# A change to a kernel

A Trainium2 kernel in Tile. Each change is traced through the code before it is run; then its result is given, and at the end why.

## The inputs

From the reference program:

~~~python
D_MODEL = 1024
BATCH = 1
SEQ = 1024
DEPTH = 1
DEC_BATCH = 8
DEC_SEQ = 8
PAST_LEN = 8192
PAGE_SIZE = 128
D_FF = 2816
POOL_WINDOWS = (2, 4, 8, 16)
N_POOL_GROUPS = 4
POOL_WIDTH = D_MODEL
POOL_GROUP = POOL_WIDTH // N_POOL_GROUPS
POOL_HIST = 16 - 1
SSD_EXPAND = 2
D_INNER = SSD_EXPAND * D_MODEL
SSD_HEAD_DIM = 64
N_SSD_HEADS = D_INNER // SSD_HEAD_DIM
N_SSD_GROUPS = 4
HEADS_PER_GROUP = N_SSD_HEADS // N_SSD_GROUPS
D_STATE = 128
CONV_WIDTH = 4
BC_DIM = N_SSD_GROUPS * D_STATE
CONV_DIM = D_INNER + 2 * BC_DIM
CHUNK = 128
N_BRANCHES = 2
IN_PROJ_DIM = POOL_WIDTH + D_INNER + CONV_DIM + N_SSD_HEADS + N_BRANCHES * D_MODEL
EPS = 1e-6
kernel_name = 'hybrid_pool_ssd_macaron_step'
~~~

The reference program's inputs, by name, type and shape:

~~~text
x_prompt: float32 [1, 1024, 1024]
x_sample: float32 [8, 8, 1024]
state_pool: float32 [1, 8, 15, 1024]
state_conv: float32 [1, 8, 3, 3072]
state_ssm: float32 [1, 8, 32, 64, 128]
norm_ffn1: float32 [1, 1024]
ffn1_w_in: float32 [1, 1024, 5632]
ffn1_w_out: float32 [1, 2816, 1024]
norm_mix: float32 [1, 1024]
w_in: float32 [1, 1024, 8224]
pool_w_group: float32 [1, 4, 256, 256]
pool_scale: float32 [1, 1024]
pool_w_out: float32 [1, 1024, 1024]
conv_w: float32 [1, 4, 3072]
conv_b: float32 [1, 3072]
dt_bias: float32 [1, 32]
a_log: float32 [1, 32]
d_skip: float32 [1, 32]
ssd_norm: float32 [1, 2048]
ssd_w_out: float32 [1, 2048, 1024]
w_o: float32 [1, 1024, 1024]
norm_ffn2: float32 [1, 1024]
ffn2_w_in: float32 [1, 1024, 5632]
ffn2_w_out: float32 [1, 2816, 1024]
norm_final: float32 [1024]
~~~

## The kernel

This version passes the check below. Parts that the changes do not touch are left out, as marked.

~~~python
from contextlib import ExitStack
import concourse.bass as bass
import concourse.tile as tile
from concourse import mybir
from concourse.masks import make_identity
from concourse._compat import with_exitstack
F32 = mybir.dt.float32
F32R = mybir.dt.float32r
I32 = mybir.dt.int32
AF = mybir.ActivationFunctionType
ALU = mybir.AluOpType
P = 128
D = 1024
KD = D // P
FF = 2816
NFF = FF // P
SEQ = 1024
NB, NT = 8, 8
NS = NB * NT
EPS = 1e-6
HIST = 15
CH = 128
NH, NG, HPG, HD, DS = 32, 4, 8, 64, 128
CONVD = 3072
OFF_U, OFF_Z, OFF_X, OFF_B, OFF_C = 0, 1024, 3072, 5120, 5632
OFF_DT, OFF_G0, OFF_G1 = 6144, 6176, 7200
HALVES = (0, 1)
NTOK = (512, 576)
PIECES = (((0, 512),), ((0, 288), (288, 576)), ((0, 256),), ((256, 576),))
HALF_OF = (0, 1, 1, 1)
NPAIR = (256, 288)
N_ACT, N_PAIR, N_BIG, N_PD = 42, 8, 3, 4
N_RAW, N_W = 6, 3
N_FX, N_S, N_PDF = 17, 4, 6
N_PLAIN, N_APART = (3, 2), 1
N_GATE = (6, 4)
PRODUCTS = (("1", 0), ("2", 1), ("6", 0), ("5", 2), ("7", 0), ("3", 2), ("4", 0))
N_FP = 4
STEP = (5.0, 3.8)
STEP_S = 1.0
POST, RIPE = 1.0, 3.0
GP = (1.5, 1.2)
HN_AT, HN_PACE, HN_R = 3.0, 3.0, 2.0
MP = 2.0
R_WAIT0 = 3.5
R_WAIT = 0.5
F_Y = 0.5
X1_AT = 4.0
T_AT, T_PACE = 2.0, 1.5
TURN_AT, CONST_AT = 60.0, 40.0
HP, HP_ST, HP_EV, HP_SC = 40, 0, 60, 80
SETS = (((0,), (1, 2), (3,)), ((0, 1), (2,), (3,)))
N_LEAD = (3, 1)
PART_AT, PART_W, PART_PACE = 20.0, 6.0, 3.0
NKK, NQ, NA = NFF // 2, 272, 32
# ... lines 56 to 61 left out
IN_PAIRS = "457"
RES2 = {2: (0, (4, 5, 6, 7)), 3: (0, (0, 1, 2, 3)), 4: (1, (0, 1, 2, 3)), 5: (1, (4, 5, 6, 7))}
X_AT, X_PACE, X_LAG, X_LAG_END = 2.0, 1.6, 6, 4
RES_PACE = 3.0
SUM_PACE = 1.5
# ... lines 67 to 76 left out
):
    nc = tc.nc
    V, S, T, G = nc.vector, nc.scalar, nc.tensor, nc.gpsimd
    dma = nc.sync.dma_start
    cp = ctx.enter_context(tc.tile_pool(name="const", bufs=1))
    sp = ctx.enter_context(tc.tile_pool(name="work", bufs=2))
    dp = ctx.enter_context(tc.tile_pool(name="dram", bufs=1, space=bass.MemoryType.DRAM))
    uid = [0]
    def nm(s):
        uid[0] += 1
        return f"{s}_{uid[0]}"
    def act(shape=(P, 576), dt=F32, name="a"):
        return sp.tile(list(shape), dt, tag="act", bufs=N_ACT, name=nm(name))
    def pair(n, name="hl"):
        t = sp.tile([P, 2, 576], F32R, tag="pair", bufs=N_PAIR, name=nm(name))
        return t[:, 0, :n], t[:, 1, :n], t
    stage = {}
    def open_stage(name, npd):
        st = ExitStack()
        stage["p"] = st.enter_context(tc.tile_pool(name=name, bufs=2))
        stage["ps"] = st.enter_context(tc.tile_pool(name=name + "_psum", bufs=8, space=bass.MemoryType.PSUM))
        stage["npd"], stage["name"] = npd, name
        return st
    def big(dt=F32, name="b"):
        return stage["p"].tile([P, 4, 576], dt, tag="big", bufs=N_BIG, name=nm(name))
    def small(shape, name="s", bufs=2, dt=F32, pool=None):
        return (pool or stage["p"]).tile(list(shape), dt, tag=name, bufs=bufs, name=nm(name))
    def fx(dt=F32, name="x"):
        if stage["name"] == "mix":
            return act((P, 576), dt, name)
        return stage["p"].tile([P, 592], dt, tag="fx", bufs=N_FX, name=nm(name))
    def psum(tag="ps", name="ps"):
        npd = stage["npd"]
        return stage["ps"].tile([P, 512], F32, tag=tag, bufs=npd if tag == "pd" else 8 - npd, name=nm(name))
# ... lines 111 to 113 left out
        def __init__(self, gen, delay):
            self.gen, self.due, self.done = gen, pe[0] + delay, False
        def step(self):
            try:
                self.due = pe[0] + (next(self.gen) or 0.0)
            except StopIteration:
                self.done = True
                chains.remove(self)
    def start(gen, delay=0.0):
        c = Chain(gen, delay)
        chains.append(c)
        return c
    def later(delay, fn):
        def g():
            fn()
            return
            yield
        return start(g(), delay)
    def hold_back(d):
        for c in chains:
            c.due += d
    def finish(c):
        while not c.done:
            c.step()
    def tick():
        while chains:
            c = min(chains, key=lambda q: q.due)
            if c.due > pe[0]:
                return
            c.step()
    def mm(out, lhsT, rhs, start=True, stop=True, free=False):
        T.matmul(out, lhsT, rhs, start=start, stop=stop, skip_group_check=free)
        pe[0] += max(out.free_size(), 64) / 2400.0 * (1 if rhs.dtype == F32R else 4)
    def tr(out, in_, idn):
        T.transpose(out, in_, idn)
        pe[0] += 0.107
    def const(shape, src, name):
        t = cp.tile(list(shape), F32, tag=name, name=name)
        nc.scalar.dma_start(t, src)
        return t
    ident = cp.tile([P, P], F32, tag="ident", name="ident")
    make_identity(nc, ident)
    ones = cp.tile([P, P], F32, tag="ones", name="ones")
    G.memset(ones, 1.0)
    mhalf = cp.tile([P, 8], F32, tag="mhalf", name="mhalf")
    G.memset(mhalf, -0.5)
    rows = []
    def row_vec(src1d, n):
        rows.append((src1d, n))
        return sum(r[1] for r in rows[:-1])
# ... lines 164 to 174 left out
    cols = cp.tile([P, nr], F32, tag="cols", name="cols")
    def load_cols(lo_, hi_):
        rt = act((P, P), name="rows")
        at = 0
        for src, n in rows:
            if lo_ <= at < hi_:
                (dma if lo_ else nc.scalar.dma_start)(rt[at - lo_ : at - lo_ + n, :], src.rearrange("(k p) -> k p", p=P))
            at += n
        yield 8
        pt = psum("ps", "prow")
        tr(pt[:, : hi_ - lo_], rt[: hi_ - lo_, :], ident[: hi_ - lo_, : hi_ - lo_])
        V.tensor_copy(cols[:, lo_:hi_], pt[:, : hi_ - lo_])
    tri = cp.tile([P, P], F32, tag="tri", name="tri")
    strict = cp.tile([P, P], F32, tag="strict", name="strict")
    tri_s = cp.tile([NS, NS], F32, tag="tri_s", name="tri_s")
    strict_s = cp.tile([NS, NS], F32, tag="strict_s", name="strict_s")
    bsel = cp.tile([NS, NB], F32, tag="bsel", name="bsel")
    bsel3 = cp.tile([96, 4], F32, tag="bsel3", name="bsel3")
    invcnt = cp.tile([P, 16], F32, tag="invcnt", name="invcnt")
    dtb = cp.tile([NH, 1], F32, tag="dtb", name="dtb")
    Abc = cp.tile([P, NH], F32, tag="Abc", name="Abc")
    Dcol = cp.tile([P, 16], F32, tag="Dcol", name="Dcol")
    hp = [0]
    late = []
    def load_consts():
        yield from load_cols(nr0, nr1)
        yield from load_cols(nr1, nr)
        for t, src in ((tri, c_tri), (strict, c_strict), (tri_s, c_tri_s), (strict_s, c_strict_s), (bsel, c_bsel),
                       (invcnt, c_invcnt.partition_broadcast(P)), (dtb, dt_bias[0].rearrange("(h o) -> h o", o=1)),
# ... lines 204 to 206 left out
        dsk = d_skip[0].rearrange("(q h) -> h q", h=2)
        for hh in range(2):
            hold(Dcol[hh * HD :], late[1][hh * HD : hh * HD + 1, 0, :1])
            dma(Dcol[hh * HD : (hh + 1) * HD, :], dsk[hh].partition_broadcast(HD))
        for i in range(3):
            hold(bsel3[i * 32 :], late[1][i * 32 : i * 32 + 1, 0, :1])
# ... lines 213 to 216 left out
    xspill = [[dp.tile([P, NTOK[h]], F32, tag=f"xs{h}_{m}", name=f"xspill{h}_{m}") for m in range(KD)] for h in HALVES]
    accd = [[dp.tile([P, NTOK[h]], F32, tag=f"ac{h}_{m}", name=f"accd{h}_{m}") for m in range(KD)] for h in HALVES]
    acs_d = [dp.tile([4, NH, CH], F32, tag=f"acsd{h}", name=f"acsd{h}") for h in HALVES]
    eac_d = [dp.tile([4, NH, CH], F32, tag=f"eacd{h}", name=f"eacd{h}") for h in HALVES]
    acs_sd = dp.tile([NH, NS], F32, tag="acssd", name="acssd")
    cd_sd = dp.tile([NH, NB], F32, tag="cdsd", name="cdsd")
    dtd_sd = dp.tile([NS, NH], F32, tag="dtdsd", name="dtdsd")
    def spill(name, n):
        return [[dp.tile([P, NTOK[h]], F32, tag=f"{name}{h}_{k}", name=f"{name}{h}_{k}") for k in range(n)] for h in HALVES]
    convd, zd, gd, dhd, dld = (spill(*a) for a in (("cv", 24), ("zd", 16), ("gd", 16), ("dh", KD), ("dl", KD)))
    xnd = [dp.tile([P, NTOK[0]], F32, tag=f"xn{k}", name=f"xnd{k}") for k in range(KD)]
    dtp = [dp.tile([P, 576], F32, tag=f"dtp{h}", name=f"dtp{h}") for h in HALVES]
    ahead = {}
    def hold(t, src):
        G.tensor_copy(t[:1, :1], src)
    def load_w(w, k0, nk, c0, ncol=P, behind=None, keep=False):
        if (k0, c0) in ahead:
            return ahead.pop((k0, c0))
        if (w.tensor.name, k0, c0) in parted:
            nth[0] += 1
            out = []
            for t, src in zip(("wh", "wl"), parted[w.tensor.name, k0, c0]):
                if nth[0] % 2:
                    o = sp.tile([P, 4 * P], F32, tag="wraw", bufs=N_RAW, name=nm(t)).bitcast(F32R)
                else:
                    o = sp.tile([P, 4 * P], F32R, tag=t, bufs=N_W, name=nm(t))
# ... lines 243 to 246 left out
        raw, wh, wl = (sp.tile([P, 4 * P], d, tag=t, bufs=n, name=nm(t))[:, : nk * ncol]
# ... lines 248 to 252 left out
        with tc.high_priority(hp[0]):
            S.activation(wh, raw, AF.Copy)
            V.tensor_tensor(wl, raw, wh.bitcast(F32), op=ALU.subtract)
        if keep:
            to = [dp.tile([P, nk * P], F32, tag=nm("part"), name=nm("part")) for _ in range(2)]
# ... lines 258 to 262 left out
    def part(w, chunks, wait=PART_W, pace=PART_PACE):
        for k0, nk, c0 in chunks:
            t = fx(name="pr")[:, : nk * P]
            dma(t.rearrange("p (k c) -> p k c", c=P),
                w[k0 * P : (k0 + nk) * P, c0 : c0 + P].rearrange("(k p) c -> p k c", p=P))
            yield wait
            a = fx(F32R, "ph")[:, : nk * P]
            split(t, a, t.bitcast(F32R))
            yield 2.0
            to = [dp.tile([P, nk * P], F32, tag=nm("part"), name=nm("part")) for _ in range(2)]
            dma(to[0], a.bitcast(F32))
            dma(to[1], t)
            parted[w.tensor.name, k0, c0] = to
            yield max(pace - 2.0, 0.5)
    def products(out, Wh, Wl, kk, cs, xs, k, nk):
        for ps_, (W, lo_) in enumerate(((Wh, False), (Wh, True), (Wl, False))):
            for (h, fh, fl), pts in zip(xs, out):
                X = (fl if lo_ else fh)[k]
                for pt, (a, b) in zip(pts, PIECES[h]):
                    mm(pt[:, : b - a], W[:, kk, cs], X[:, a:b],
                       start=(k == 0 and ps_ == 0), stop=(k == nk - 1 and ps_ == 2))
    def banks(xs, tag, name):
        return [[psum(tag, name) for _ in PIECES[x[0]]] for x in xs]
    def dense(w, rk0, nk, c0, xs, tag="pd", name="pd", keep=False):
        out = banks(xs, tag, name)
        for kb in range(0, nk, 4):
            n4 = min(4, nk - kb)
            wh, wl = load_w(w, rk0 + kb, n4, c0, keep=keep and xs[0][0] == 0)
            for kk in range(n4):
                products(out, wh, wl, kk, slice(0, P), xs, kb + kk, nk)
                tick()
        return out
    def dense2(w, rk0, c0, xs, tags=("pd", "pd"), name="pd"):
        wh, wl = load_w(w, rk0, 2, c0, 2 * P)
        for j in range(2):
            out = banks(xs, tags[j], name)
            for k in range(2):
                products(out, wh, wl, k, slice(j * P, (j + 1) * P), xs, k, 2)
            yield out
            tick()
    def split(src, hi, lo, scale=1.0):
        S.activation(hi, src, AF.Identity, scale=scale)
        if isinstance(scale, float) and scale == 1.0:
            V.tensor_tensor(lo, src, hi.bitcast(F32), op=ALU.subtract)
        else:
            V.scalar_tensor_tensor(lo, src, scale, hi.bitcast(F32), op0=ALU.mult, op1=ALU.subtract)
    def rsqrt(r, ss):
        G.tensor_tensor(r, ss, mhalf[: ss.shape[0], : ss.shape[1]], op=ALU.pow)
    def along(out, r, i, n=P):
        tr(out, r[:n, i : i + 1].broadcast_to([n, P]), ident[:n, :n])
    def rstd(tiles, h, count, out, pace=1.0):
        N = NTOK[h]
        nch = 4 + h
        s = act((P, N), name="ssq")
        for i, x in enumerate(tiles):
            if i == 0:
                S.activation(s, x, AF.Square)
            else:
                q = act((P, N), name="sq")
                S.activation(q, x, AF.Square)
                V.tensor_tensor(s, s, q, op=ALU.add)
            if i % 2:
                yield pace
        yield 2.0 * max(pace, 0.75)
        pt = psum("ps", "pss")
        for c in range(nch):
            n = P if c < 4 else NS
            mm(pt[:n, c : c + 1], s[:, c * P : c * P + n], ones[:, 0:1])
        sm = small((P, 3, 5), "rsm", 2, pool=sp)
        v = sm[:, 2, :nch]
        if h == 1:
            G.memset(sm[:, 2, 4:5], 1.0)
        V.tensor_scalar(sm[:, 2, :4], pt[:, :4], 1.0 / count, EPS, op0=ALU.mult, op1=ALU.add)
        if h == 1:
            V.tensor_scalar(sm[:NS, 2, 4:5], pt[:NS, 4:5], 1.0 / count, EPS, op0=ALU.mult, op1=ALU.add)
        rsqrt(sm[:, 0, :nch], v)
        yield R_WAIT0
        r = act((P, N), name="r")
        pr = psum("ps", "prb")
        for c in range(4):
            along(pr[:, c * P : (c + 1) * P], sm[:, 0], c)
        S.copy(r[:, :512], pr)
        if h == 1:
            along(pt[:, 64:128], sm[:, 0], 4, NS)
            S.copy(r[:, 512:], pt[:, 64:128])
        yield R_WAIT
        out.append(r)
        yield 1.5
    def scaled(out, pts, h, r):
        for pt, (a, b) in zip(pts, PIECES[h]):
            V.tensor_tensor(out[:, a:b], pt[:, : b - a], r[:, a:b], op=ALU.mult)
    def func(out, pts, h, f, scale=1.0):
        for pt, (a, b) in zip(pts, PIECES[h]):
            S.activation(out[:, a:b], pt[:, : b - a], f, scale=scale)
    def wino_weights(w, ka, kb, nk, ca, cb, raws=None):
        if raws is None:
            raws = wino_raw(w, ka, kb, nk, ca, cb)
        a11, a12, a21, a22 = raws
        def add(a, b, op, name):
            t = stage["p"].tile([P, 4 * P], F32, tag="wsum", bufs=N_S, name=nm(name))[:, : nk * P]
            with tc.high_priority(hp[0]):
                G.tensor_tensor(t, a, b, op=op)
            return t
        def parts(a):
            wh, wl = (sp.tile([P, 4 * P], F32R, tag=t, bufs=N_W, name=nm(t))[:, : nk * P] for t in ("wh", "wl"))
            with tc.high_priority(hp[0]):
                S.activation(wh, a, AF.Copy)
                V.tensor_tensor(wl, a, wh.bitcast(F32), op=ALU.subtract)
            return wh.rearrange("p (k c) -> p k c", c=P), wl.rearrange("p (k c) -> p k c", c=P)
        yield parts(a11)
        yield parts(a12)
        s1 = add(a21, a22, ALU.add, "s1")
        s2 = add(s1, a11, ALU.subtract, "s2")
        yield parts(s2)
        yield parts(s1)
        s3 = add(a11, a21, ALU.subtract, "s3")
        yield parts(s3)
        s4 = add(a12, s2, ALU.subtract, "s4")
        yield parts(s4)
        yield parts(a22)
    def wino_raw(w, ka, kb, nk, ca, cb):
        out = []
        for k0, c0 in ((ka, ca), (kb, ca), (ka, cb), (kb, cb)):
            raw = sp.tile([P, 4 * P], F32, tag="wraw", bufs=N_RAW, name=nm("wraw"))[:, : nk * P]
            dma(raw.rearrange("p (k c) -> p k c", c=P), w[k0 * P : (k0 + nk) * P, c0 : c0 + P].rearrange("(k p) c -> p k c", p=P))
            out.append(raw)
        return out
    def wino(weights, nk, xs, after, beside=True):
        banks = [[None] * 3 for _ in xs]
        for (p, b), (wh, wl) in zip(PRODUCTS, weights):
            for i, (h, X) in enumerate(xs):
# ... lines 394 to 412 left out
                tick()
    def combine(h, xn, hi, lo, hl, X, pace):
        n = NPAIR[h]
        f, s_ = slice(0, n), slice(n, 2 * n)
# ... lines 417 to 420 left out
        def sub(out, a, b):
            G.tensor_tensor(out, a, b, op=ALU.subtract)
        def put(src, p, a=None, b=None):
            both = None
            if a is None:
                t = act((P, 576), F32R, "X")
                a, b = t[:, f], t[:, s_]
                both = t[:, : 2 * n].rearrange("p (a b) -> p a b", a=2)
            S.activation(a, src, AF.Copy)
            V.tensor_tensor(b, src, a.bitcast(F32), op=ALU.subtract)
            X[p].append((a, b) if h else both)
        for i in range(4):
# ... lines 433 to 437 left out
            put(a[:, s_], "5")
            yield pace
            sub(a[:, f], t2, a[:, f])
            sub(b[:, f], b[:, f], t2)
            put(a[:, f], "7")
            yield pace
        yield None
        for i in range(4):
            put(xn[4 + i][:, f], "4", hi[i][:, s_], lo[i][:, s_])
            if h == 0:
                X["4"][i] = hl[i][:, :, s_]
            yield pace
    def ffn_in(wi, ff, xs):
        out = {}
        def after0(p, i, bk):
            A, B, C = bk
# ... lines 454 to 460 left out
            def halves(o, x):
                G.tensor_tensor(o, x[:, f], x[:, s_], op=ALU.add)
# ... lines 463 to 486 left out
        def after(p, i, bk):
# ... lines 488 to 491 left out
            A, B, C = (b[:, :n] if b is not None else None for b in bk)
# ... lines 493 to 507 left out
                V.tensor_tensor(o["t5"], A, o["t5"], op=ALU.add)
            elif p == "3":
                V.tensor_tensor(g2, C, o["t2"], op=ALU.add)
                S.activation(g2, g2, AF.Silu)
            else:
                V.tensor_tensor(g1, g1, A, op=ALU.mult)
                G.tensor_tensor(g2, g2, o["t5"], op=ALU.mult)
                produced(ff, h, o["g"])
        wino(wino_weights(wi, 0, 4, 4, ff * P, FF + ff * P), 4, xs, after)
    def ffn_in_plain(wi, ff, x):
        h = x[0]
        g = fx(name="g")
        pg, pu = banks([x], "pd", "pg")[0], banks([x], "pd", "pu")[0]
        for kb in (0, 4):
            ws = [load_w(wi, kb, 4, c0 + ff * P) for c0 in (0, FF)]
            for kk in range(4):
                for pts, (wh, wl) in zip((pg, pu), ws):
                    products([pts], wh, wl, kk, slice(0, P), [x], kb + kk, KD)
                    tick()
        func(g, pg, h, AF.Silu)
        for pt, (a, b) in zip(pu, PIECES[h]):
            V.tensor_tensor(g[:, a:b], g[:, a:b], pt[:, : b - a], op=ALU.mult)
        dma(hdram[h][ff], g[:, : NTOK[h]])
        produced(ff, h, g, True)
    made, summing = {}, []
    def produced(ff, h, g, spilled=False):
        made[ff, h] = None if spilled else g
        kk, odd = divmod(ff, 2)
        if odd:
            if h == 1:
                dma(xq["5"][kk], g[:, NA : NA + 2 * NQ])
        elif h == 0:
            dma(xq["2"][kk][:, :512], g[:, :512])
        else:
            dma(xq["2"][kk][:, 512 : 512 + NA], g[:, :NA])
        if odd and all((2 * kk + i, q) in made for i in range(2) for q in HALVES):
            summing.append(start(sums(kk), SUM_PACE))
    def sums(kk):
        t = {}
        for i in range(2):
            for h in HALVES:
                g = made.pop((2 * kk + i, h))
                if g is None:
                    g = fx(name="gr")
                    dma(g[:, : NTOK[h]], hdram[h][2 * kk + i])
                    yield 2.0
                t[i, h] = g
        late_ = []
        e0, e1, o0, o1 = t[0, 0], t[0, 1], t[1, 0], t[1, 1]
        a, s, b0, b1, n = slice(0, 512), slice(512, 512 + NA), slice(NA, NA + 512), slice(NA + 512, 2 * NA + 512), 2 * NQ
        def both(p, out, x0, x1, y, op):
            G.tensor_tensor(out[:, a], x0[:, a], y[:, b0], op=op)
            G.tensor_tensor(out[:, s], x1[:, :NA], y[:, b1], op=op)
            late_.append((xq[p][kk], out[:, :n]))
        def keep():
            while len(late_) > 1:
                dma(*late_.pop(0))
        both("7", fx(name="s7"), o0, o1, o1, ALU.add)
        yield SUM_PACE
        G.tensor_tensor(o0[:, a], o0[:, a], e0[:, a], op=ALU.subtract)
        G.tensor_tensor(o0[:, s], o1[:, :NA], e1[:, :NA], op=ALU.subtract)
        late_.append((xq["4"][kk], o0[:, :n]))
        yield SUM_PACE
        keep()
        both("6", fx(name="s6"), e0, e1, e1, ALU.add)
        yield SUM_PACE
        keep()
        both("1", fx(name="s1"), e0, e1, o1, ALU.add)
        yield SUM_PACE
        keep()
        G.tensor_tensor(e1[:, NA : NA + n], e1[:, NA : NA + n], o1[:, NA : NA + n], op=ALU.subtract)
        late_.append((xq["3"][kk], e1[:, NA : NA + n]))
        yield SUM_PACE
        keep()
        yield SUM_PACE
        dma(*late_.pop(0))
    def operands(prep, plain):
        X, behind = [{}, {}], []
        for h in HALVES:
            finish(prep[h][0])
            x = prep[h][1][0]
            gen = combine(h, x[3], x[1], x[2], x[4], X[h], T_PACE)
            def first(gen):
                for p in gen:
                    if p is None:
                        return
                    yield p
            c = start(first(gen), T_AT)
            plain(x[:3])
            behind.append(start(rest(c, gen)))
        for c in behind:
            finish(c)
        return X
    def ffn(wi, wo, prep, after, half=None, side=None):
        def plain(x):
            for ff in range(N_PLAIN[x[0]]):
                ffn_in_plain(wi, ff, x)
        X = operands(prep, plain)
# ... lines 606 to 614 left out
        if side:
            finish(side)
        second(wo, after, half)
    def second_weights(wo, p, kp, n2, m0):
        raws = []
        for x, y in BLOCKS2[p]:
            raw = sp.tile([P, 4 * P], F32, tag="wraw", bufs=N_RAW, name=nm("wraw"))[:, : n2 * 2 * P]
# ... lines 622 to 625 left out
        with tc.high_priority(hp[0]):
            if len(raws) > 1:
                s = stage["p"].tile([P, 4 * P], F32, tag="wsum", bufs=N_S, name=nm("ws"))[:, : n2 * 2 * P]
                G.tensor_tensor(s, raws[0], raws[1], op=ALU.subtract if p in MINUS2 else ALU.add)
            else:
                s = raws[0]
            nth[0] += len(raws) == 1
            if len(raws) > 1 or nth[0] % 5 < 3:
                wh, wl = (sp.tile([P, 4 * P], F32R, tag=t, bufs=N_W, name=nm(t))[:, : n2 * 2 * P] for t in ("wh", "wl"))
            else:
                wh, wl = (stage["p"].tile([P, 4 * P], F32R, tag="wsum", bufs=N_S, name=nm(t))[:, : n2 * 2 * P] for t in ("wh", "wl"))
            S.activation(wh, s, AF.Copy)
            V.tensor_tensor(wl, s, wh.bitcast(F32), op=ALU.subtract)
        return [t.rearrange("p (k c) -> p k c", c=2 * P) for t in (wh, wl)]
    def second(wo, after, half):
        X, C, touched = {p: [] for p in ORDER2}, {}, set()
        n = 2 * NQ
        def fetch_x(p, kks, pace, lag=X_LAG):
            loaded = []
            def part_x(t, a):
                S.activation(a[:, :n], t[:, :n], AF.Identity)
                V.tensor_tensor(t[:, :n].bitcast(F32R), t[:, :n], a[:, :n].bitcast(F32), op=ALU.subtract)
                X[p].append((a, t.bitcast(F32R)))
            for kk in kks:
                if p in IN_PAIRS and kk < N_PAIR:
                    a, t, _ = pair(576, "hp")
                    t = t.bitcast(F32)
                else:
                    t, a = act((P, 576), F32, "hr"), act((P, 576), F32R, "hh")
                dma(t[:, :n], xq[p][kk])
                loaded.append((t, a))
                if len(loaded) > lag:
                    part_x(*loaded.pop(0))
                yield pace
            while loaded:
                part_x(*loaded.pop(0))
                yield pace
        def residual(h, ms):
            loaded = []
            for m in ms + (None,):
                if m is not None:
# ... lines 667 to 670 left out
                    if len(loaded) < 2:
                        continue
                m_, t = loaded.pop(0)
                o = C[m_, h][:, : NTOK[h]]
                V.tensor_tensor(o, o, t, op=ALU.add)
                yield RES_PACE
        def add(pt, m, side, c, sign):
# ... lines 678 to 684 left out
            for h, at, of, w in to:
# ... lines 686 to 691 left out
                V.scalar_tensor_tensor(o, pt[:, of : of + w], 0.5 * sign, o, op0=ALU.mult, op1=ALU.add)
        finish(start(fetch_x(ORDER2[0], range(NKK - 1), 0.0)))
        ahead = []
        for at, p in enumerate(ORDER2):
            if at + 1 < len(ORDER2):
                last = at + 2 == len(ORDER2)
                ahead.append(start(fetch_x(ORDER2[at + 1], range(NKK), *((1.4, X_LAG_END) if last else (X_PACE, X_LAG))),
                                   15.0 if last else X_AT if at else 6.0))
            if at in RES2:
                res = start(residual(*RES2[at]), 3.0)
            for m0 in (0, 2):
                pts = [[psum("ps" if j and m0 and at < 5 else "pd", "po") for _ in range(2)] for j in range(2)]
                kps = [(kp,) for kp in range(0, NKK, 2)]
                if at >= 5:
                    kps = [kps[0] + kps[1]] + kps[2:-2] + [kps[-2] + kps[-1]]
                for run in kps:
                    W2 = [(kp, min(2, NKK - kp), second_weights(wo, p, kp, min(2, NKK - kp), m0)) for kp in run]
                    for j in range(2):
                        for kp, n2, W in W2:
                            for k in range(n2):
                                while len(X[p]) <= kp + k:
                                    ahead[at - 1].step()
                                xh, xl = X[p][kp + k]
                                for i, (w, x) in enumerate(((0, xh), (0, xl), (1, xh))):
                                    for c in range(2):
                                        mm(pts[j][c][:, :NQ], W[w][:, k, j * P : (j + 1) * P], x[:, c * NQ : (c + 1) * NQ],
                                           start=kp + k == 0 and i == 0, stop=kp + k == NKK - 1 and i == 2)
                                tick()
                    if at == 0 and m0 == 0 and run[0] == 2:
                        while summing:
                            finish(summing.pop())
                        finish(start(fetch_x(p, range(NKK - 1, NKK), 0.0)))
                with tc.high_priority(HP_EV):
                    for j in range(2):
                        for c in range(2):
                            for y, side, sign in INTO2[p]:
                                add(pts[j][c], 4 * y + m0 + j, side, c, sign)
            if at in RES2:
                finish(res)
            if p == "7":
                after(0, [C[m, 0] for m in range(KD)])
            if p == "3" and half:
                half(1, [C[m, 1] for m in range(KD)])
        after(1, [C[m, 1] for m in range(KD)])
    def rest(c, gen):
        finish(c)
        yield from gen
    xq = {p: [dp.tile([P, 2 * NQ], F32, tag=f"xq{p}_{k}", name=f"xq{p}_{k}") for k in range(NKK)] for p in ORDER2}
    hdram = [[dp.tile([P, NTOK[h]], F32, tag=f"hd{h}_{k}", name=f"hd{h}_{k}") for k in range(NFF)] for h in HALVES]
    def blocks_of(h):
        bl = [(x_prompt[0, (4 * h + i) * P : (4 * h + i + 1) * P, :], i * P, P) for i in range(4)]
        if h == 1:
            bl.append((x_sample.rearrange("b t d -> (b t) d"), 512, NS))
        return bl
    def load_x(h, out):
        N = NTOK[h]
# ... lines 748 to 782 left out
        for k in range(KD):
# ... lines 784 to 791 left out
            if h == 1:
                ps_ = pq[:, k * NS : (k + 1) * NS]
                S.activation(x[:, 512:N], ps_, AF.Copy, scale=g)
                V.tensor_scalar_mul(a[:, 512:N], ps_, g)
            (G if k % 2 else V).tensor_tensor(b[:, :N], x[:, :N], a[:, :N].bitcast(F32), op=ALU.subtract)
            hi[k], lo[k], xn[k], hl[k] = a, b, x, both
            yield 0.9
# ... lines 799 to 814 left out
    def norm_parts(xt, h, gi, out, pace=1.0, away=None, pace_r=None):
        N = NTOK[h]
        rr = []
        yield from rstd([t[:, :N] for t in xt], h, D, rr, pace_r or pace)
        hi, lo, xn, hl = [], [], [], []
        for k in range(KD):
            x = fx(name="xn") if k >= 4 and not away else act((P, 576), name="xn")
            a, b, both = (act((P, 576), F32R, "hi"), act((P, 576), F32R, "lo"), None) if h else pair(576)
            V.scalar_tensor_tensor(x[:, :N], xt[k][:, :N], cols[:, gi + k : gi + k + 1], rr[0], op0=ALU.mult, op1=ALU.mult)
            split(x[:, :N], a[:, :N], b[:, :N])
            hi.append(a)
            lo.append(b)
            xn.append(x)
            hl.append(both)
            yield pace
            if away:
                dma(away[k], x[:, :N])
# ... lines 832 to 834 left out
    def after1(h, xt):
# ... lines 836 to 838 left out
        def away():
            for m in range(KD):
                dma(xspill[h][m], xt[m][:, : NTOK[h]])
                yield 2.0
        start(away(), 5.0)
        if h == 1:
            finish(prep1m[0][0])
            _, hi, lo, _, hl = prep1m[0][1][0]
            xn = [fx(name="xn") if k >= 4 else act((P, 576), name="xn") for k in range(KD)]
# ... lines 848 to 851 left out
    def mix_dt(h, xs):
        N = NTOK[h]
# ... lines 854 to 857 left out
        for pt, (a, b) in zip(pd, PIECES[h]):
            S.activation(dfm[:, a:b], pt[:NH, : b - a], AF.Identity, bias=dtb)
        def chain():
            yield 8
# ... lines 862 to 926 left out
    uhist = cp.tile([P, KD, HIST], F32, tag="uhist", name="uhist")
    chist = cp.tile([P, 24, 3], F32, tag="chist", name="chist")
    W = w_in[0]
    BASE = {"c": OFF_X, "u": OFF_U, "z": OFF_Z, "g": OFF_G0}
    BEFORE = {"c": 3, "u": HIST, "z": 0, "g": 0}
    work, hists, poster, hurry = [], {}, [None], [False]
    def post(gen):
        work.append((pe[0] + RIPE, gen))
    def post_gate(h, i, x):
        S.activation(x, x, AF.Tanh, scale=0.5)
        dma(gd[h][i], x)
        yield POST
    def post_z(h, i, x):
        S.activation(x, x, AF.Silu)
        dma(zd[h][i], x)
        yield POST
    def post_conv(h, ct, raw, new):
        N = NTOK[h]
# ... lines 945 to 952 left out
        for o, f in parts:
            S.activation(o, f(0), AF.Identity, bias=cols[:, i_cb + ct : i_cb + ct + 1], scale=w[0])
        yield POST
        for j in range(1, 4):
# ... lines 957 to 965 left out
    def post_u(h, k, raw, smp):
        N = NTOK[h]
# ... lines 968 to 984 left out
        V.scalar_tensor_tensor(dd[:, :512], cur[:, HIST : HIST + 512], 1.0 / w, raw[:, HIST : HIST + 512],
                               op0=ALU.mult, op1=ALU.subtract)
        if h == 0:
            V.tensor_tensor(dd[:, : w - 1], cur[:, HIST : HIST + w - 1], invcnt[:, : w - 1], op=ALU.mult)
            V.tensor_tensor(dd[:, : w - 1], dd[:, : w - 1], raw[:, HIST : HIST + w - 1], op=ALU.subtract)
        else:
            V.scalar_tensor_tensor(dd[:, 512:576].rearrange("p (b t) -> p b t", t=NT), curs[:, :, HIST:], 1.0 / w,
                                   smp[0][:, :, HIST:], op0=ALU.mult, op1=ALU.subtract)
        yield POST
        dh = fx(F32R, "dh")
# ... lines 995 to 1011 left out
    def done(kind, i, h, raw):
        H, N = BEFORE[kind], NTOK[h]
        if kind in "zg":
            post((post_z if kind == "z" else post_gate)(h, i, raw[:, :N]))
            return
        keep = (chist if kind == "c" else uhist)[:, i, :]
        if h == 0:
            G.memset(raw[:, :H], 0.0)
            G.tensor_copy(keep, raw[:, 512 : 512 + H])
        else:
            G.tensor_copy(raw[:, :H], keep)
        new = raw[:, H + 512 : H + 576].rearrange("p (b t) -> p b t", t=NT)
        smp = None
# ... lines 1025 to 1030 left out
        else:
            if h == 1:
                smp = hists.pop(("u", i))
                G.tensor_copy(smp[0][:, :, HIST:], new)
            post(post_u(h, i, raw, smp))
# ... lines 1036 to 1038 left out
    def ct0(i):
        return 16 + i % 4 if i >= 16 else i // 2
# ... lines 1041 to 1064 left out
    def proj_pair(kind, ia, ib, xs):
# ... lines 1066 to 1074 left out
            def turn():
                for q, i in enumerate((ia, ib)):
                    smp = fx(name="urs")[:, :552].rearrange("p (q b r) -> p q b r", q=3, b=NB)
                    smp = [smp[:, q_] for q_ in range(3)]
                    pt = psum("ps", "puh")
                    tr(pt[:, :120], t[:120, q * P : (q + 1) * P], ident[:120, :120])
                    S.copy(smp[0][:, :, :HIST], pt[:, :120].rearrange("p (b r) -> p b r", r=HIST))
                    hists["u", i] = smp
            later(6.0, turn)
        def after(p, i, bk):
# ... lines 1085 to 1093 left out
            A, B, C = bk
# ... lines 1095 to 1100 left out
        def leave(p, h, n, o, af, as_, bf, bs, *bk):
            A, B, C = (x[:, :n] if x is not None else None for x in bk)
# ... lines 1103 to 1117 left out
    def in_proj(prep):
        dts = []
        def plain(x):
            h = x[0]
            dts.append(mix_dt(h, [x]))
            for i in range(N_GATE[h]):
                pg = dense(W, 0, KD, OFF_G0 + i * P, [x], name="pg0")[0]
                t = fx(name="t0")
                func(t, pg, h, AF.Tanh, 0.5)
                dma(gd[h][i], t[:, : NTOK[h]])
        X = operands(prep, plain)
        both = [(h, X[h]) for h in HALVES]
        last = [False]
        def worker():
            while work or not last[0]:
                if work and (last[0] or hurry[0] or work[0][0] <= pe[0]):
                    yield from work.pop(0)[1]
                else:
                    yield 1.0
# ... lines 1137 to 1151 left out
        for c_ in dts + [split_so, c]:
            finish(c_)
        dma(new_pool_s[0, :, 0:7, :], state_pool[0, :, 8:HIST, :])
        return ahead_d
    def load_d(h, k):
        out = []
        for src in (dhd, dld):
            t = act((P, NTOK[h]), F32R, "d")
            dma(t.bitcast(F32), src[h][k])
            out.append(t)
        return out
    st = open_stage("ffn1", N_PDF)
    finish(start(load_cols(0, nr0)))
    prep1 = [(start(load_x(h, o)), o) for h, o in ((0, []), (1, []))]
    for _ in range(5):
# ... lines 1167 to 1171 left out
    def turn():
        for h in HALVES:
            yield from turn_x(h)
    start(turn(), TURN_AT)
    start(load_consts(), CONST_AT)
    hp[0] = HP
    so_chunks = [(g * 4, 4, m * P) for g in range(NG) for m in range(KD)]
    def side():
        yield from part(ffn2_w_in[0], [(kb, 4, c0 + ff * P) for ff in range(N_PLAIN[0]) for kb in (0, 4) for c0 in (0, FF)])
        yield from part(w_o[0], [(kb, 4, m * P) for m in range(KD) for kb in (0, 4)])
    ffn(wi1, ffn1_w_out[0], prep1, after1, side=side())
    ahead_d = in_proj(prep1m)
    st.close()
    st = open_stage("mix", N_PD)
    hstate = [None] * NG
    wg = pool_w_group[0]
    def reload(h):
        t = []
        for m in range(KD):
            x_ = act((P, NTOK[h]), name="xr")
            dma(x_, xspill[h][m])
            t.append(x_)
        return t
    def pool_branch():
        f = [([None] * KD, [None] * KD) for h in HALVES]
        d = ahead_d
        def fetch_d(gi):
            for h in HALVES:
                for k in (2 * gi, 2 * gi + 1):
                    if k not in d[h]:
                        d[h][k] = load_d(h, k)
        fetch_d(0)
        for gi in range(4):
            if gi < 3:
                fetch_d(gi + 1)
            wh, wl = load_w(wg[gi], 0, 2, 0, 2 * P)
            xs = [(h, *zip(*(d[h].pop(k) for k in (2 * gi, 2 * gi + 1)))) for h in HALVES]
            for j in range(2):
                m = gi * 2 + j
# ... lines 1211 to 1222 left out
        for m in range(KD):
# ... lines 1224 to 1228 left out
            for kb in (0, 4):
                wh, wl = load_w(pool_w_out[0], kb, 4, m * P)
                for h in HALVES:
                    for kk in range(4):
                        products([out[h]], wh, wl, kk, slice(0, P), [(h, *f[h])], kb + kk, KD)
                        tick()
            for h in HALVES:
# ... lines 1236 to 1239 left out
    def spread(Bf, xs4):
        out = []
        for i in range(2):
            tok = slice(512 + 32 * i, 544 + 32 * i)
            xr = act((P, 5, 96), name="xr")
            S.copy(xr[:, :4, :].rearrange("p j (r t) -> p j r t", r=3), xs4[:, :, tok].unsqueeze(2).broadcast_to([P, 4, 3, 32]))
            S.copy(xr[:, 4, :].rearrange("p (r t) -> p r t", r=3), Bf[:, tok].unsqueeze(1).broadcast_to([P, 3, 32]))
            out.append(xr)
        return out
    def sample_part(g, i, xr, dtd3):
# ... lines 1250 to 1256 left out
        S.activation(X3, xd, AF.Copy)
        V.tensor_tensor(X3[32:64], xd[32:64], X3[32:64].bitcast(F32), op=ALU.subtract)
        B3 = small((96, P), "B3", 1, F32R)
        S.activation(B3, pb[:96, :P], AF.Copy)
        V.tensor_tensor(B3[64:96], pb[64:96, :P], B3[64:96].bitcast(F32), op=ALU.subtract)
        bb = act((P, 4, P), F32R, "bblk")[:96]
        V.tensor_tensor(bb, B3.bitcast(F32).unsqueeze(1).broadcast_to([96, 4, P]),
                        bsel3.unsqueeze(2).broadcast_to([96, 4, P]), op=ALU.mult)
        return X3, bb
    def ssd_a(h, g, c, Bf, Cf, xs4, dts, h0s):
        dt, acs, dtd, cd, cdp = dts
        smp = c == 4
        L = NS if smp else CH
# ... lines 1270 to 1285 left out
        if not smp:
            pairs_ = eac_d[h][c, g * HPG : (g + 1) * HPG].rearrange("(q h) l -> h q l", h=2)
            for hh in range(2):
                dma(ea[hh * HD : (hh + 1) * HD], pairs_[hh].partition_broadcast(HD))
        if smp:
            xrs = spread(Bf, xs4)
# ... lines 1292 to 1322 left out
        for q, ab in enumerate(abs_):
            av = ab.rearrange("p (q h) l -> p q h l", h=2)
            ev = ea[:, q * (hq // 2) : (q + 1) * (hq // 2), :]
            for hh in range(2 if smp else 0):
                S.activation(ev[hh * HD : (hh + 1) * HD], av[hh * HD : (hh + 1) * HD, :, hh, :], AF.Exp)
            for i in range(hq):
                S.activation(ab[:L, i, :], ab[:L, i, :], AF.Relu, bias=acs[:L, hc + q * hq + i : hc + q * hq + i + 1], scale=-1.0)
# ... lines 1330 to 1332 left out
    UNITS = [(pr, bh) for bh in range(2) for pr in range(4)]
    def load_state(g, u):
        gp = g * 4 + u[0]
        t = act((P, 4, P), name="h0")
        dma(t, state_ssm[0, u[1] * 4 : u[1] * 4 + 4, 2 * gp : 2 * gp + 2].rearrange("b h p n -> (h p) b n"))
        return t
    def ssd_b(h, g, c, a, hold, Cf, y4, dts, h0s):
        dt, acs, dtd, cd, cdp = dts
        abs_, xp, xd, ea, btok, L, tok = a
        smp = c == 4
        hc = c * NH + g * HPG
        hcs = slice(hc, hc + HPG)
        ysl = y4[:, :, tok]
        first = h == 0 and c == 0
        if smp:
            units = UNITS
            def turn(h0):
                pt = psum("ps", "ph0T")
                for b in range(4):
                    tr(pt[:, b * P : (b + 1) * P], h0[:, b, :], ident)
                hT = act((P, 4, P), name="h0T")
                S.copy(hT.rearrange("p b n -> p (b n)"), pt)
                return hT
            hTs = {}
            yield STEP_S
            for i, (pr, bh) in enumerate(units):
                if i + 3 < len(units):
                    h0s[i + 3] = load_state(g, units[i + 3])
                hTs[pr], h0 = turn(h0s[i]), h0s.pop(i)
                gp = g * 4 + pr
                for b in range(4):
# ... lines 1364 to 1390 left out
        py = psum("ps", "pyd")
        for i in range(HPG):
            m_ = abs_[i // abs_[0].shape[1]][:L, i % abs_[0].shape[1], :]
            hh = slice((i % 2) * HD, (i % 2 + 1) * HD)
            mm(py[hh, (i // 2) * L : (i // 2 + 1) * L], xp[:L, i * HD : (i + 1) * HD], m_)
        pyv = py[:, : 4 * L].rearrange("p (q l) -> p q l", l=L)
        if first:
# ... lines 1398 to 1422 left out
    def ssd_group(h, g, Bf, Cf, xs4, dts, zs, behind=None):
        y4 = xs4
        prev, h0s = None, {}
        step = STEP[h]
        for c in range(4 + h):
# ... lines 1428 to 1436 left out
                behind()
            if prev:
                prev += (ssd_st(h, g, *prev, dts),)
            a = yield from ga
            yield step
            if prev:
                yield from ssd_b(h, g, *prev, Cf, y4, dts, h0s)
            prev = (c, a)
        yield step
        yield from ssd_b(h, g, *prev, ssd_st(h, g, *prev, dts), Cf, y4, dts, h0s)
        if h == 1:
            pt = psum("ps", "pfin")
            for j in range(4):
                tr(pt[:, j * P : (j + 1) * P], hstate[g][:, j * P : (j + 1) * P], ident)
            fo = act((P, 512), name="fin")
            S.copy(fo, pt)
            dma(new_ssm_p[0, 0, g * HPG : (g + 1) * HPG].rearrange("(q h) p n -> (h p) q n", h=2),
                fo.rearrange("p (q n) -> p q n", n=P))
    def gating(h, g, y4, zs, out):
        N = NTOK[h]
        for j in range(4):
            (G if j % 2 and (h, g) != (1, NG - 1) else V).tensor_tensor(y4[:, j, :N], y4[:, j, :N], zs[j], op=ALU.mult)
            yield GP[0]
        rr = []
        yield from rstd([y4[:, j, :N] for j in range(4)], h, 512, rr, GP[0])
        while h * NG + g - 2 >= freed[0]:
            yield 1.0
        yh, yl = [], []
        for j in range(4):
            a, b, _ = pair(N, "yhl")
            V.tensor_tensor(y4[:, j, :N], y4[:, j, :N], rr[0], op=ALU.mult)
            split(y4[:, j, :N], a, b, cols[:, i_sn + g * 4 + j : i_sn + g * 4 + j + 1])
            yh.append(a)
            yl.append(b)
            yield GP[1]
        out.append((h, yh, yl))
        yield 7
    freed = [0]
    def fetch(h, g):
        N = NTOK[h]
        Bf, Cf = (small((P, 576), "bc", 4)[:, :N] for _ in range(2))
        xs4 = big(name="xs4")
        dma(Bf, convd[h][16 + g])
        dma(Cf, convd[h][20 + g])
        for j in range(4):
            dma(xs4[:, j, :N], convd[h][4 * g + j])
        return Bf, Cf, xs4
    def fetch_dts(h):
        t = small((P, 576), "dts", 2)
# ... lines 1486 to 1488 left out
        if h == 1:
# ... lines 1490 to 1493 left out
            csrc = cd_sd.rearrange("(q h) b -> h q b", h=2)
            for hh in range(2):
                dma(cdp[hh * HD : (hh + 1) * HD], csrc[hh].partition_broadcast(HD))
        return [t[:, :n], t[:, 160 : 160 + n], t[:, 320:448], t[:, 448:576], (cdp, dtd3)]
    gated = {}
    def scan():
        todo = [(h, g) for h in HALVES for g in range(NG)]
        dts = [fetch_dts(0)]
        cur = fetch(*todo[0])
        for i, (h, g) in enumerate(todo):
# ... lines 1504 to 1506 left out
            def ahead_g():
                if i + 1 < len(todo):
                    nxt.append(fetch(*todo[i + 1]))
            if i:
                ahead_g()
            yn, zs = [], []
            yield from ssd_group(h, g, *cur, dts[h], zs, None if i else ahead_g)
            gated[h, g] = start(gating(h, g, cur[2], zs, yn), GP[1]), yn
            cur = nxt[0] if nxt else None
    cs = start(scan())
    cs.step()
    def scanned(h, g):
        while (h, g) not in gated:
            cs.step()
        finish(gated[h, g][0])
        return gated[h, g][1][0]
    def ynorm(h, gs):
        ys = [scanned(h, g) for g in gs]
        return h, sum((y[1] for y in ys), []), sum((y[2] for y in ys), [])
    def merge_head(h, acc, left):
        N, t1, count = NTOK[h], [None] * KD, [0]
        def run():
            for m in range(KD):
                t1[m], ac = act((P, N), name="t1"), act((P, N), name="ac")
                dma(t1[m], gd[h][KD + m])
                dma(ac, accd[h][m])
                yield MP
                while left[0] <= m:
                    yield 1.0
                V.scalar_tensor_tensor(acc[m], t1[m], 1.0, acc[m], op0=ALU.add, op1=ALU.mult)
                G.tensor_tensor(acc[m], acc[m], ac, op=ALU.add)
                count[0] += 1
        return start(run(), MP), t1, count
    def ssd_out(h, gs, acc, left):
        lead = N_LEAD[h] if len(gs) > 1 else 1
        for ms in (tuple(range(lead)),) + tuple((m,) for m in range(lead, KD)):
            pbs = [banks([(h,)], "pd", "pso")[0] for _ in ms]
            for i, g in enumerate(gs):
                _, yh, yl = scanned(h, g)
                before_ = [None] * (4 * i)
                for m, pb in zip(ms, pbs):
                    wh, wl = load_w(ssd_w_out[0], g * 4, 4, m * P)
                    for kk in range(4):
                        products([pb], wh, wl, kk, slice(0, P), [(h, before_ + yh, before_ + yl)], 4 * i + kk, 4 * len(gs))
                        tick()
            for m, pb in zip(ms, pbs):
# ... lines 1553 to 1562 left out
    def merge(h, gs, acc, first):
        N = NTOK[h]
# ... lines 1565 to 1581 left out
    def out_proj(h, mh, ml):
        N = NTOK[h]
        out = []
        for ms in ((0, 1),) + tuple((m,) for m in range(2, KD)):
# ... lines 1586 to 1591 left out
            for kb in (0, 4):
                for m, pts in zip(ms, po):
                    wh, wl = load_w(w_o[0], kb, 4, m * P)
                    for kk in range(4):
                        products([pts], wh, wl, kk, slice(0, P), [(h, mh, ml)], kb + kk, KD)
                        tick()
            for m, pts, x_ in zip(ms, po, xs):
# ... lines 1599 to 1623 left out
    st = open_stage("ffn2", N_PDF)
    finish(c)
    prep2.append(((lambda o: (start(norm_parts(x1, 1, i_g2, o, 0.5), 0.5), o)))([]))
    nfb = []
# ... lines 1628 to 1630 left out
    def turn_out(g, q, i, tag="ps"):
        h, _, c0, n = parts[g][i]
        pt = psum(tag, "ptf")
        for k in range(4):
            tr(pt[:n, k * P : (k + 1) * P], xf[g][q * 4 + k][:, c0 : c0 + n], ident)
        junk, t = fx(name="junk")[:, :512], act((P, 512), name="xtok")
        S.activation(junk[:n], pt[:n], AF.Square, accum_out=fss[g][:n, q, i : i + 1])
        V.tensor_tensor(t[:n], pt[:n], nfb[q][:n], op=ALU.mult)
        heads[g].append(t)
    def final_head(g):
        if not nfb:
            for q in range(2):
                nfb.append(act((P, 512), name="nfb"))
                dma(nfb[q], norm_final[q * 512 : (q + 1) * 512].partition_broadcast(P))
        fss.append(small((P, 4, 6), "fss", 2, pool=sp))
        if g == 1:
            G.memset(fss[g], 1.0)
        yield 1.0
        for i in range(len(parts[g])):
            turn_out(g, 0, i)
            yield 0.7 if g else 1.5
# ... lines 1652 to 1677 left out
    def half2(g, xt):
        finish(fin[-1])
        xf.append(xt)
        fin.append(start(final_head(g)))
    def after2(g, xt):
        if g == 0:
            def whole():
                xf.append(xt)
                yield from final_head(0)
                yield from final(0)
            fin.append(start(whole(), 2.0))
            return
        finish(fin[-1])
        fin.append(start(final(g)))
    ffn(ffn2_w_in[0], ffn2_w_out[0], prep2, after2, half=half2)
    for c in fin:
        finish(c)
    st.close()
_INS = ['x_prompt', 'x_sample', 'state_pool', 'state_conv', 'state_ssm', 'norm_ffn1', 'ffn1_w_in',
# ... lines 1697 to 1699 left out
_OUTS = [((1, 1024, 1024), 'float32'), ((8, 8, 1024), 'float32'), ((1, 1, 15, 1024), 'float32'),
         ((1, 1, 3, 3072), 'float32'), ((1, 1, 32, 64, 128), 'float32'), ((1, 8, 15, 1024), 'float32'),
         ((1, 8, 3, 3072), 'float32'), ((1, 8, 32, 64, 128), 'float32')]
def _constants():
    import numpy as np
    i = np.arange(128)
    tri = (i[:, None] <= i[None, :]).astype(np.float32)
    strict = (i[:, None] > i[None, :]).astype(np.float32)
    j = np.arange(64)
    same = j[:, None] // 8 == j[None, :] // 8
    tri_s = (same & (j[:, None] <= j[None, :])).astype(np.float32)
    strict_s = (same & (j[:, None] > j[None, :])).astype(np.float32)
    bsel = (j[:, None] // 8 == np.arange(8)[None, :]).astype(np.float32)
    inv = (1.0 / np.arange(1, 17)).astype(np.float32)
    return {"tri": tri, "strict": strict, "tri_s": tri_s, "strict_s": strict_s, "bsel": bsel, "invcnt": inv}
def kernel(**inputs):
    import numpy as _np
    import concourse.bacc as _bacc
    import concourse.tile as _tile
    from concourse import mybir as _mybir
    from concourse.bass_utils import run_bass_kernel_spmd as _run
    nc = _bacc.Bacc("TRN2", target_bir_lowering=False, num_devices=1)
    arrays, args = {}, []
    named = [(n, _np.ascontiguousarray(inputs[n])) for n in _INS] + list(_constants().items())
    for name, a in named:
        arrays[f"in_{name}_dram"] = a
        args.append(nc.dram_tensor(f"in_{name}_dram", a.shape, _mybir.dt.from_np(a.dtype), kind="ExternalInput").ap())
    for i, (shape, dtype) in enumerate(_OUTS):
        dt = _mybir.dt.from_np(_np.dtype(dtype))
        args.append(nc.dram_tensor(f"out_{i}_dram", shape, dt, kind="ExternalOutput").ap())
# ... lines 1730 to 1734 left out
~~~

## The check

Each version is built for the chip and then run in the instruction-level simulator with its race detector on. The run must end, and the outputs must be finite and agree with the reference within bounds. A version can fail by a data race, a semaphore race, a deadlock, NaN or inf, wrong values, a read of memory that it has not written, or a refusal by the build. The simulator fills memory that was never written with NaN and refuses most reads of bytes that still belong to an earlier tile. Tile gives a tile its slot at its first write; tiles of one tag take their slots in the order in which the code first writes them, while other ready work may be reordered; a deadlock over slots is found when the kernel is built.

## Change 1, to the kernel above

~~~diff
--- before.py
+++ after.py
@@ -529,7 +529,7 @@
             V.tensor_tensor(g[:, a:b], g[:, a:b], pt[:, : b - a], op=ALU.mult)
         dma(hdram[h][ff], g[:, : NTOK[h]])
         produced(ff, h, g, True)
-    made, summing = {}, []
+    made, summing, kept = {}, [], []
     def produced(ff, h, g, spilled=False):
         made[ff, h] = None if spilled else g
         kk, odd = divmod(ff, 2)
@@ -568,7 +568,10 @@
         G.tensor_tensor(o0[:, s], o1[:, :NA], e1[:, :NA], op=ALU.subtract)
         late_.append((xq["4"][kk], o0[:, :n]))
         yield SUM_PACE
-        keep()
+        if kk < NKK - 1:
+            keep()
+        else:
+            kept.append(late_.pop(0)[1])
         both("6", fx(name="s6"), e0, e1, e1, ALU.add)
         yield SUM_PACE
         keep()
@@ -720,7 +723,11 @@
                     if at == 0 and m0 == 0 and run[0] == 2:
                         while summing:
                             finish(summing.pop())
-                        finish(start(fetch_x(p, range(NKK - 1, NKK), 0.0)))
+                        t, a = kept.pop(), act((P, 576), F32R, "hh")
+                        S.activation(a[:, :n], t, AF.Identity)
+                        b = act((P, 576), F32R, "hr")
+                        V.tensor_tensor(b[:, :n], t, a[:, :n].bitcast(F32), op=ALU.subtract)
+                        X[p].append((a, b))
                 with tc.high_priority(HP_EV):
                     for j in range(2):
                         for c in range(2):
~~~

### Trace

1. The diff, hunk by hunk.
 - Hunk 1: `made, summing, kept = {}, [], []` adds an empty Python list. No memory is touched.
 - Hunk 2, in `sums`: for kk < NKK - 1 (NKK = 22 // 2 = 11, so kk 0 to 9) `keep()` stays. For kk = 10 it becomes `kept.append(late_.pop(0)[1])`. This touches list `late_`, one tile behind it and one DMA into an `xq` tile.
 - Hunk 3, in `second`: the load of operand kk = 10 of the first product is replaced by a split of `kept.pop()` into two new tiles of tag "act", F32R, [128, 576], columns 0 to 543.

2. Which tile does the pop take? For kk = 10, `both("7", fx(name="s7"), o0, o1, o1, ALU.add)` appends `(xq["7"][10], s7[:, :544])`. After one yield, `late_.append((xq["4"][kk], o0[:, :n]))` appends the second entry, so `late_` is [7, 4].
 The old `keep()` had `while len(late_) > 1: dma(*late_.pop(0))`, and sent 7 to DRAM, leaving [4]. The new line takes entry 0, which is s7, and drops its destination. So `kept` holds s7, the operand of product "7", and `late_` is [4].

3. Do the remaining DMAs still go out? After "6", the list is [4, 6] and `keep()` sends 4. After "1" it is [6, 1] and 6 goes. After "3" it is [1, 3] and 1 goes. The final `dma(*late_.pop(0))` sends 3. For kk = 10, then, `xq["4"]`, `["6"]`, `["1"]` and `["3"]` are written, and `xq["7"][10]` is not. For kk = 0 and kk = 5 the path is unchanged and all five are written.
 Is there any other printed writer of `xq["7"]`? `produced` writes only `xq["5"]` and `xq["2"]`. None is printed, although `ffn` and `ffn_in` are partly left out.

4. Is the list filled before it is popped? `while summing: finish(summing.pop())` drives every sums chain to its end before `kept.pop()`. Chains already finished stay in `summing` and `finish` returns at once on them. kk = 10 appends once per ffn and `second` pops once per ffn. The pop finds one entry.

5. Are the new operands legal? `S.activation(a[:, :n], t, AF.Identity)` reads F32 SBUF and writes an F32R tile, the form that `part_x` uses. The VectorE subtract reads t and `a` viewed as F32, all starting at partition 0, so there is no quadrant mismatch of the kind the Trainium skill's page on VectorE describes. `b` is F32R and is what `mm` expects. The ScalarE-to-VectorE edge through `a` goes through tracked tiles, so Tile orders it. `n = 2 * NQ` = 544 equals the width of `out[:, :n]`. This closes.

6. Slots: `fetch_x` for kk = 10 took two "act" tiles if p was in "457" (10 is not below N_PAIR = 8) and two otherwise. The new code takes two as well. s7 lives longer in tag "fx" (17 slots). After s7 the chain takes only s6 and s1 in that tag, and the printed `second` takes none before the pop. No cycle is visible.

7. Is s7 what the first product needs? The appended pair goes to `X[p]` with p = ORDER2[0], and `X[p][10]` must be the operand of that product. ORDER2 is in the left-out lines 56 to 61, so its first entry has to be found from printed uses, or left open.
 Let e_0, e_1 be the even ff rows on token sides 0 and 1, and o_0, o_1 the odd rows. Side 0 is 512 tokens of half 0 plus 32 of half 1. The stored operands are: "1" = e_0 + o_1, "2" = e_0, "3" = e_1 - o_1, "4" = o_0 - e_0, "5" = o_1, "6" = e_0 + e_1, "7" = o_0 + o_1. These are Strassen's right factors.
 With them, side 0 outputs are M1 + M4 - M5 + M7 and M2 + M4. Side 1 outputs are M3 + M5 and M1 - M2 + M3 + M6.

8. Which position can "7" hold? In `second`, `if p == "7": after(0, [C[m, 0] for m in range(KD)])` hands over half 0, which lies wholly in side 0. That needs 1, 2, 4 and 5 already added, so "7" is at index 4 or later.
 A second line agrees: RES2 entries 2 and 3 add the residual to half 0 at `at` = 2 and 3, with `V.tensor_tensor(o, o, t, op=ALU.add)` finished there. Handing half 0 over at `at` = 0 would precede these. `after2(0, ...)` reads its tiles soon after it is called, so half 0 must be complete at the hand-over. The passing kernel therefore has ORDER2[0] different from "7".
 That "3" triggers `half` also fits: M3 + M5 completes the upper side 1 block, and "6" is left for last.

9. First consequence. At `at` = 0, with p other than "7", the pair put in `X[p][10]` is the split of o_0 + o_1 rather than, for instance, o_0 - e_0 if p is "4". Row block kk = 10 of that product is multiplied with a wrong but finite operand. That alone would make wrong values.

10. Second consequence. At the index before "7", `fetch_x("7", range(NKK), ...)` starts. Trips kk = 0 and kk = 5 read `xq["7"][0]` and `xq["7"][5]`, written by `sums`. The last trip, kk = 10, does `dma(t[:, :n], xq[p][kk])` from `xq["7"][10]`. By step 3 no printed line has written that DRAM tile in the first ffn.
 Could an earlier run have left data there? `xq` is created once with `bufs=1` and one tag per tile, and the first ffn is the first user. So the read is of memory never written, on every schedule. The fill is NaN.

11. Is there a race in the new path? s7 is written by GpSimd and read by ScalarE and VectorE as tracked tiles, and nothing overwrites it before those reads. `o0`, still headed to `xq["4"][10]`, is not changed after its subtraction. This closes.

12. Weighing. The substitution of s7 in the first product gives wrong values, visible only at the output comparison. The load of `xq["7"][10]` is met earlier, while the kernel runs (or is refused when the tile has no write), and it is certain. NaN would be the same fault. The remaining doubt is the unseen ORDER2: only with "7" first would both faults vanish, and the `after(0, ...)` line contradicts that. The forecast is a read of memory never written.

Verdict before the run: it reads memory that it has not written, or goes out of bounds (chance of passing: 7 in 100).

### Result

The version produced NaN or inf.

~~~text
NonfiniteError: xq7_10_330 has 69632 nan elements, 100%
~~~

## Trying a fix

Steps 2 and 10 found this: `xq7_10_330` is `xq["7"][10]`, and 69632 = 128 × 544, the whole tile. The queue's head was taken regardless of product. The repair must send it and keep the entry for `ORDER2[0]`, likely "4", by its destination.

~~~diff
--- before.py
+++ after.py
@@ -562,5 +562,9 @@
         def keep():
             while len(late_) > 1:
-                dma(*late_.pop(0))
+                to, src = late_.pop(0)
+                if kk == NKK - 1 and to is xq[ORDER2[0]][kk]:
+                    kept.append(src)
+                else:
+                    dma(to, src)
         both("7", fx(name="s7"), o0, o1, o1, ALU.add)
         yield SUM_PACE
@@ -569,8 +573,5 @@
         late_.append((xq["4"][kk], o0[:, :n]))
         yield SUM_PACE
-        if kk < NKK - 1:
-            keep()
-        else:
-            kept.append(late_.pop(0)[1])
+        keep()
         both("6", fx(name="s6"), e0, e1, e1, ALU.add)
         yield SUM_PACE
~~~

The operand of "7" reaches DRAM again, and exactly the first product's operand for kk = 10 stays on chip, so NaN and wrong factor both go. `o0` is not changed after its subtraction; `s1` would be safe too. The new risks are a longer-held slot and the unseen `ORDER2`: if it began with "2" or "5", `kept` would be empty. The delayed load of kk = 10 until the sums finish argues for "4" or "1". Chance of passing: 88 in 100.

The patched version passed the check.

The run confirms, in the simulator and not on a chip, that the patch cures the fault and that `kept` is filled before the pop. It gives up no part of the change: one operand still skips its DRAM round trip. The pass does not prove the try's "likely "4"", a guess at the left-out `ORDER2`, since the patch picks by destination and would serve "1" too.

## Why change 1 failed

The rule comes from the account of the simulator under "The check": memory never written is filled with NaN. A store may be dropped only where no later load needs its DRAM tile. Before the change, `keep()` and the final `dma` sent all five entries of `late_`, and `produced` stored the operands of "2" and "5", so each load of `fetch_x` had its store.

A chip would be harmed too (not run): product "7" would use whatever those DRAM bytes held.

The trace in hindsight. The forecast had the cause right but not the kind of failure: it said a read of memory never written, and the check reported NaN. Steps 2, 3 and 10 decided the case, and they hold; step 12 and the verdict put the unwritten or refused read ahead of NaN.

Steps 7 to 10 worked around the left-out `ORDER2`, inferring from `after(0, ...)` that "7" is not first. The message settles this, since `fetch_x` loads kk = 10 from DRAM only for later products. The absence of another writer in the left-out lines, open in step 3, is settled too.

The second fault, s7 as the first product's last operand (step 9), was not shown by the run, which ended on the NaN before any comparison of outputs. The patched version lacks it, because `kept` there takes only the entry bound for the tile of `ORDER2[0]`.

To carry over. When a change keeps one entry of a delayed-store list in SBUF instead of storing it, write out the list at that point, check which entry the pop takes, and confirm that every DRAM tile loaded later still has its store.
